# A change to a kernel

A Trainium2 kernel in raw Bass. Each change is traced through the code before it is run; then its result is given, and at the end why.

## The inputs

From the reference program:

~~~python
D_MODEL = 1024
BATCH = 1
SEQ = 256
DEPTH = 1
CHUNK = 64
D_MIX = D_MODEL
ATTN_HEADS = 8
ATTN_KV_HEADS = 2
HEAD_DIM = 64
ATTN_GROUP = ATTN_HEADS // ATTN_KV_HEADS
WINDOW = 128
WIN_CHUNKS = WINDOW // CHUNK
BAND = (WIN_CHUNKS + 1) * CHUNK
D_ATTN = ATTN_HEADS * HEAD_DIM
D_KV = ATTN_KV_HEADS * HEAD_DIM
POOL_WINDOWS = (2, 4, 8, 16)
POOL_GROUPS = len(POOL_WINDOWS)
D_POOL = D_MIX - D_ATTN
POOL_GROUP_DIM = D_POOL // POOL_GROUPS
D_IN = D_ATTN + 2 * D_KV + D_POOL
REL_BUCKETS = 32
REL_MAX_DIST = 128
PEER_KEYS = 128
PEER_EXPERTS = PEER_KEYS * PEER_KEYS
PEER_HEADS = 8
PEER_TOPK = 16
PEER_QDIM = 256
PEER_HALF = PEER_QDIM // 2
PEER_TOKEN_BLOCK = 128
EPS = 1e-6
NEG_INF = -1e30
N_HEADS = 8
HEAD_DIM_2 = D_MODEL // N_HEADS
ATTN_WIDTH = N_HEADS * HEAD_DIM_2
ROT_DIM = HEAD_DIM_2 // 4
ROPE_THETA = 500000.0
MOBA_BLOCK = 256
MOBA_TOPK = 3
Q_CHUNK = 32
LRU_WIDTH = D_MODEL
LRU_BLOCKS = 4
LRU_BLOCK_WIDTH = LRU_WIDTH // LRU_BLOCKS
CONV_WIDTH = 4
LRU_C = 8.0
def setup_inputs(seed=0):
    out = dict(first_inputs(seed))
    for name, value in second_inputs(seed + 1).items():
        if name != "x":
            out[name + "_2"] = value
    return out
def setup_inputs(seed=0):
    import zlib
    import numpy as np
    out = dict(_drawn_inputs(seed))
    spreads = {}
    factors = {'norm1_g': 3.441,
     'q_norm_g': 8.0,
     'k_norm_g': 8.0,
     'attn_sinks': 8.0,
     'pool_scale': 11.863,
     'norm2_g': 56.696,
     'b_rg_a_2': 64.0,
     'b_rg_i_2': 64.0,
     'rel_bias': 3.382,
     'attn_pre_norm_2': 6.232,
     'attn_post_norm_2': 32.027,
     'conv_b_2': 43.223,
     'mlp_pre_norm_2': 28.8,
     'mlp_post_norm_2': 33.855}
    for name, (base, spread) in spreads.items():
        noise = np.random.default_rng([zlib.crc32(name.encode()), seed]).standard_normal(out[name].shape)
        drawn = base * np.exp(spread * noise) if base else spread * noise
        out[name] = jnp.asarray(drawn.astype(out[name].dtype))
    for name, factor in factors.items():
        out[name] = (out[name] * factor).astype(out[name].dtype)
    return out
~~~

## The kernel

This version passes the check below. Parts that the changes do not touch are left out, as marked.

~~~python
import math
from contextlib import ExitStack
import numpy as np
import concourse.bass as bass
from concourse import mybir
F32 = mybir.dt.float32
F32R = mybir.dt.float32r
U32 = mybir.dt.uint32
ALU = mybir.AluOpType
ACT = mybir.ActivationFunctionType
AX = mybir.AxisListType.X
P = 128
SEQ = 256
NT = SEQ // P
D = 1024
NC_ = D // P
# ... lines 17 to 19 left out
HEADS = 8
KV = 2
HD = 64
QK_COLS = (HEADS + KV) * HD
CHUNK = 64
REL_LO = -(P + P - 1)
REL_N = 384
POOL_WINDOWS = (2, 4, 8, 16)
PAD = 16
PH = 8
TOPK = 16
# ... lines 31 to 36 stand in the diff
SPLIT = 4
# ... lines 38 to 46 stand in the diff
F_BA, F_BL, F_UP = 84, 92, 100
C_N1, C_PS, C_AP, C_CW, C_CB, C_BA, C_BI, C_LAM, C_MP, C_QG, C_END = 0, 8, 12, 20, 52, 60, 68, 76, 84, 92, 94
def bc(ap, axis, n):
    a = ap.unsqueeze(axis)
    shape = list(a.shape)
    shape[axis] = n
    return a.broadcast_to(shape)
# ... lines 54 to 57 left out
def build(nc, A, out):
    ctx = ExitStack()
    with ctx:
        def sb(name, shape, dt=F32):
            return ctx.enter_context(nc.sbuf_tensor(name, shape, dt))
        def sem(name):
            return ctx.enter_context(nc.semaphore(name))
        ps = ctx.enter_context(nc.psum_tensor("ps", [P, 8, 512], F32))
        def banks(b, n=1):
            return ps[:, b:b + n, :].rearrange("p b n -> p (b n)")
# ... lines 68 to 71 left out
        xT = sb("xT", [P, 2, NC_, SEQ], F32R)
        with nc.sbuf_tensor("arena", [P, 16384], F32) as arena:
            pass
        sb("arena_lower", [P, 12288])
        yT = sb("yT", [P, 2, NC_, SEQ], F32R)
        arena2 = sb("arena2", [P, 6144])
        bias = sb("bias", [P, HEADS, SEQ])
        causal = sb("causal", [P, SEQ])
        prob = sb("prob", [P, 3072])
        row_gain = sb("row_gain", [P, D])
        ident = sb("ident", [P, P])
        cols = sb("cols", [P, C_END])
# ... lines 84 to 89 left out
        eps_col = sb("eps_col", [P, 1])
        root = sb("root", [P, NT])
        rinv = sb("rinv", [P, NT])
        qk_ss = sb("qk_ss", [P, 2 * 10])
        qk_root = sb("qk_root", [P, 2 * 10])
        qk_inv = sb("qk_inv", [P, 2, 10])
# ... lines 96 to 109 left out
        qn = view(arena, 0, NT, 5, P)
        qk_sq = view(arena, 1280, NT, QK_COLS)
# ... lines 112 to 114 left out
        pdiff = view(arena, 5824, 4, SEQ)
        qT = view(arena, 6848, NT, 4, P)
        kT = view(arena, 7872, SEQ)
        v1 = view(arena, 8128, NT, KV, 2, HD)
        inv_cnt = view(arena, 9408, 4, SEQ)
        pool_w = view(arena, 10432, 4, P)
        qpT = view(prob, 2048, 2, 2, SEQ)
        rel_tab = view(arena, 10944, REL_N)
# ... lines 123 to 167 left out
        rel_dram = nc.dram_tensor("rel_scratch", (HEADS, REL_N), F32).ap()
        x_ld = [sem(f"x_ld{t}") for t in range(NT)]
        cols_ld, sinks_ld, pool_ld, row_ld, cst_ld, subk_ld = map(
            sem, ("cols_ld", "sinks_ld", "pool_ld", "row_ld", "cst_ld", "subk_ld"))
        rel_st, bias_ld, out_st = map(sem, ("rel_st", "bias_ld", "out_st"))
        w_ready = [sem(f"w_ready{i}") for i in range(RING)]
        w_used, w_hi, w_lo, rgw_ld = map(sem, ("w_used", "w_hi", "w_lo", "rgw_ld"))
        const_ready = sem("const_ready")
        spare_set = sem("spare_set")
        sq_done, root_done, inv_done = map(sem, ("sq_done", "root_done", "inv_done"))
        xn_done, tr_done, xT_act, xT_dve = map(sem, ("xn_done", "tr_done", "xT_act", "xT_dve"))
        rel_mm, rel_cp = sem("rel_mm"), sem("rel_cp")
        qksq_done, v1_done, qkms, qkroot, qkinv_s, qn_done = map(
# ... lines 181 to 188 stand in the diff
            sem, ("pT_done", "pT_evac", "pv_done", "aT_done", "aT_lo"))
        mix_added = sem("mix_added")
        spx, spa = sem("spx"), sem("spa")
        sc_done, sc_evac = sem("sc_done"), sem("sc_evac")
        tk = sem("tk")
        ex_done, gates_done = sem("ex_done"), sem("gates_done")
        uv_ready = [sem(f"uv_ready{i}") for i in range(GRING)]
        dots_done, gel_done, w_done, diag_made, v_used = map(
            sem, ("dots_done", "gel_done", "w_done", "diag_made", "v_used"))
        x2_done = sem("x2_done")
# ... lines 199 to 208 left out
        passed = {nc.gpsimd.engine: sem("passed_pool"), nc.vector.engine: sem("passed_dve")}
        block = ctx.enter_context(nc.Block())
        @block.sync
        def _(sp_):
            for t in range(NT):
                sp_.dma_start(x[:, t, :], A["x"][:, t, :]).then_inc(x_ld[t], 16)
            for n in range(RING):
                sp_.dma_start(ring[:, n, :], A["weights"][n]).then_inc(w_ready[n], 16)
            def next_weight(n):
# ... lines 218 to 230 stand in the diff
                    sp_.dma_start(pool_w[:], A["pool_w"]).then_inc(pool_ld, 16)
                if n == 10:
                    sp_.dma_start(row_gain[:], A["norm2_g"].broadcast_to([P, D])).then_inc(row_ld, 16)
                if n == 12:
                    sp_.dma_start(subk[:], A["subkeys"]).then_inc(subk_ld, 16)
            groups = (W_END - 4 * RING) // RING
            with sp_.Fori(0, groups) as j:
                for s in range(RING):
                    sp_.wait_ge(w_lo, j * RING + (3 * RING + s + 1))
                    sp_.dma_start(ring[:, s, :], A["weights"][RING * (j + 4) + s]).then_inc(w_ready[s], 16)
# ... lines 241 to 243 left out
        def _(pool):
# ... lines 245 to 256 left out
            def split_lo(n, i=None):
                if i is None:
                    pool.wait_ge(w_hi, n + 1)
                else:
                    hold(pool, w_hi, i * 8 + (n + 1))
                pool.tensor_tensor(w_hl[:, n % SPLIT, 1, :], ring[:, n % RING, :],
                                   w_hl[:, n % SPLIT, 0, :].bitcast(F32), ALU.subtract).then_inc(w_lo, 1)
# ... lines 264 to 268 left out
            def gather(h, c):
                n = h * SLOTS + c
                if n >= GRING:
                    pool.wait_ge(v_used, n - GRING + 1)
                pool.indirect_dma_start(uv_ring[:, n % GRING, :], None, A["peer_uv"],
                                        bass.IndirectOffsetOnAxis(idx_all[:, h, c:c + 1], 0))\
                    .then_inc(uv_ready[n % GRING], 16)
            for h in range(PH):
                for c in range(SLOTS):
# ... lines 278 to 286 stand in the diff
                for n in range(W_X2 + 8, W_X2 + 16):
                    split_lo(n, i)
        @block.scalar
        def _(act):
            act.dma_start(cols[:], A["cols"]).then_inc(cols_ld, 16)
            act.dma_start(onehot[:], A["onehot"]).then_inc(cst_ld, 16)
            act.dma_start(rel_sb[:], A["rel_bias"]).then_inc(cst_ld, 16)
            def square_sum(t, src):
                act.activation(xn[:, t, :], src, ACT.Square, accum_out=ssq[:, t:t + 1]).then_inc(sq_done, 1)
            def load_root_table():
                act.activation(root_spare[:], root_spare[:], ACT.Sqrt)
            def square_root(r, t):
                act.wait_ge(sq_done, norm_at(r, t) + 1 if r else 2)
                act.activation(root[:, t:t + 1], ssq[:, t:t + 1], ACT.Sqrt, bias=eps_col[:],
                               scale=1.0 / D).then_inc(root_done, 1)
            def split_hi(n, i=None, step=8):
                def at(value, scale):
                    return value if i is None else i * scale + value
                act.wait_ge(w_ready[n % RING], at(16 * (n // RING + 1), step // RING * 16))
                if n >= SPLIT:
                    act.wait_ge(w_used, at(n - SPLIT + 1, step))
                act.activation(w_hl[:, n % SPLIT, 0, :], ring[:, n % RING, :], ACT.Identity).then_inc(w_hi, 1)
            def evac_xT(k, t, gain, chunks=range(NC_)):
                for c in chunks:
                    if c % 4 == 0:
                        act.wait_ge(tr_done, 4 * k + 2 * t + c // 4 + 1)
                    i = act.activation(xT[:, 0, c, t * P:(t + 1) * P],
                                       banks(2 * t, 2)[:, c * P:(c + 1) * P], ACT.Identity,
                                       scale=1.0 if gain is None else cols[:, gain + c:gain + c + 1])
# ... lines 316 to 324 left out
                square_root(0, t)
            act.wait_ge(cols_ld, 16)
            split_hi(0)
# ... lines 328 to 357 stand in the diff
            def exponentials(b, tile=None):
                for t in range(NT):
                    act.wait_ge(negm_done, 2 * b + t + 1)
                    for h in range(HEADS):
                        i = act.activation(prob_view(t)[:, h, :], prob_view(t)[:, h, :], ACT.Exp,
                                           bias=negm[:, t, h:h + 1], accum_out=den[:, t, h:h + 1])
# ... lines 364 to 368 left out
            def evac_probT(b, groups=range(6)):
                for g in groups:
                    act.wait_ge(pT_done, 6 * b + g + 1)
                    act.copy(prob_group(b, g), banks(4 * b + g % 2)).then_inc(pT_evac, 1)
            def heads_out(t, kv):
                n = 2 * t + kv
                act.wait_ge(pv_done, n + 1)
                src = banks((2, 3, 0, 1)[n]).rearrange("p (c r n) -> p c r n", c=2, r=2)
                for r in range(2):
                    rows = slice(r * HD, (r + 1) * HD)
# ... lines 379 to 385 stand in the diff
            for n in range(W_OUT + AHEAD + 1, W_OUT + AHEAD + 4):
                split_hi(n)
            evac_probT(0, range(0, 2))
            split_hi(W_OUT + AHEAD + 4)
            for kv in range(KV):
                heads_out(0, kv)
# ... lines 392 to 422 left out
            def pair_weights(h, p):
# ... lines 424 to 427 left out
                for m in (n, n + 1):
                    if m >= GRING:
                        act.wait_ge(v_used, m - GRING + 1)
                    act.activation(diag[:, m % GRING, :], ident[:], ACT.Identity,
                                   scale=wts[:, m:m + 1]).then_inc(diag_made, 1)
# ... lines 433 to 440 left out
            for h in range(PH):
                for p in range(SLOTS // 2):
                    pair_weights(h, p)
                    late, step = divmod(2 * (h * SLOTS // 2 + p), SLOTS_PER_QUERY)
                    m = QUERIES_FIRST + late
                    if step == 0 and m < 2 * PH:
                        split_hi(W_PQ + m + AHEAD)
                    if step == SLOTS_PER_QUERY - 2 and m <= 2 * PH:
                        if m < 2 * PH:
# ... lines 450 to 456 stand in the diff
                    if h == PH - 1 and p == 0:
                        act.wait_ge(tk, topk_at(PH - 1, 0) + TOPK_STAGES)
                        act.dma_start(rope_cos, A["rope_cos"]).then_inc(cst_ld, 16)
# ... lines 460 to 471 left out
            for m in range(8):
                split_hi(W_X2 + m + AHEAD)
                act.wait_ge(w_used, W_X2 + m + 1)
                act.activation(xc[:, m, :], banks((F_X2 + m) % 2)[:, 0:SEQ], ACT.Identity,
                               scale=cols[:, C_CW + 24 + m:C_CW + 25 + m],
                               bias=cols[:, C_CB + m:C_CB + m + 1]).then_inc(proj_evac, 1)
            def swap_rows(n):
                act.wait_ge(proj_evac, F_QK2 + 8 * n + 8)
                half = ROT // 2
# ... lines 481 to 490 left out
            for f in range(16):
                dst, col = (Rg, C_BA) if f < 8 else (Ig, C_BI)
# ... lines 493 to 575 left out
        def _(dve):
# ... lines 577 to 587 left out
            def split_lo(pair, c, src):
                return dve.tensor_tensor(pair[:, 1, c, :], src, pair[:, 0, c, :].bitcast(F32), ALU.subtract)
            def evac_xT(k, t, gain, chunks=range(NC_)):
                for c in chunks:
                    if c % 4 == 0:
                        dve.wait_ge(xT_act, 4 * k + 2 * t + c // 4 + 1)
                    src = banks(2 * t, 2)[:, c * P:(c + 1) * P]
                    i = dve.scalar_tensor_tensor(out=xT[:, 1, c, t * P:(t + 1) * P], in0=src,
                                                 scalar=1.0 if gain is None else cols[:, gain + c:gain + c + 1],
                                                 in1=xT[:, 0, c, t * P:(t + 1) * P].bitcast(F32),
                                                 op0=ALU.mult, op1=ALU.subtract)
                    if c % 4 == 3:
                        i.then_inc(xT_dve, 1)
            lam = cols[:, C_LAM:C_LAM + 8]
            dve.wait_ge(cols_ld, 16)
# ... lines 603 to 610 stand in the diff
            for t in range(NT):
                rstd(0, t)
# ... lines 613 to 618 stand in the diff
                    count[0] += 1
                    i.then_inc(spx, 1)
                    dve.wait_ge(spx, count[0])
                dve.wait_ge(spa, 1)
                chain(dve.tensor_scalar(sp[:, 3, :], sp[:, 1, :], 2.0, None, ALU.add))
                chain(dve.reciprocal(sp[:, 4, :], sp[:, 3, :]))
                chain(dve.tensor_tensor(sp[:, 3, :], sp[:, 1, :], sp[:, 4, :], ALU.mult))
                chain(dve.tensor_tensor(sp[:, 4, :], sp[:, 3, :], sp[:, 3, :], ALU.mult))
                chain(dve.tensor_scalar(sp[:, 5, :], sp[:, 4, :], 1.0 / 19, 1.0 / 17, ALU.mult, ALU.add))
                for n in (15, 13, 11, 9, 7, 5, 3, 1):
                    chain(dve.tensor_tensor(sp[:, 6, :], sp[:, 5, :], sp[:, 4, :], ALU.mult))
                    chain(dve.tensor_scalar(sp[:, 5, :], sp[:, 6, :], 1.0 / n, None, ALU.add))
                chain(dve.tensor_tensor(sp[:, 6, :], sp[:, 5, :], sp[:, 3, :], ALU.mult))
                chain(dve.tensor_scalar(sp[:, 7, :], sp[:, 2, :], 0.0, None, ALU.max))
                chain(dve.scalar_tensor_tensor(out=sp[:, 5, :], in0=sp[:, 6, :], scalar=2.0, in1=sp[:, 7, :],
                                               op0=ALU.mult, op1=ALU.add))
                chain(dve.tensor_scalar(s8[:], sp[:, 5, :], -8.0, None, ALU.mult))
                chain(dve.tensor_scalar(s8n[:], sp[:, 5, :], 8.0, None, ALU.mult))
# ... lines 637 to 658 stand in the diff
            end = PAD + SEQ
            dve.tensor_tensor(sumA[:, :, 1:end], pp[:, :, 1:end], pp[:, :, 0:end - 1], ALU.add).then_inc(pool_step, 1)
            for n, (lo, w, src, dst) in enumerate(((3, 2, sumA, sumB), (7, 4, sumB, sumA), (15, 8, sumA, sumB))):
                dve.wait_ge(pool_step, n + 1)
                dve.tensor_tensor(dst[:, n + 1:, lo:end], src[:, n + 1:, lo:end], src[:, n + 1:, lo - w:end - w],
                                  ALU.add).then_inc(pool_step, 1)
            dve.wait_ge(pool_step, 4)
            for g in range(4):
                src = (sumA, sumB)[g % 2]
                dve.tensor_tensor(src[:, g, PAD:], src[:, g, PAD:], inv_cnt[:, g, :], ALU.mult).then_inc(pool_step, 1)
            dve.wait_ge(pool_step, 8)
# ... lines 670 to 686 stand in the diff
                    dve.tensor_tensor(mx[:, t, :], mx[:, t, :], sinks[:], ALU.max).then_inc(mx_step, 1)
                    dve.wait_ge(mx_step, 2 * t + 2)
                    dve.tensor_tensor(sinkm[:, t, :], sinks[:], mx[:, t, :], ALU.subtract)
                else:
                    dve.wait_ge(mx_step, 4 + t + 1)
                dve.tensor_scalar(negm[:, t, :], mx[:, t, :], -1.0, None, ALU.mult).then_inc(negm_done, 1)
            def probabilities(b, t):
                dve.wait_ge(exp_done, 2 * b + t + 1)
                if b == 0:
                    dve.tensor_tensor(den[:, t, :], den[:, t, :], esink[:, t, :], ALU.add).then_inc(den_step, 1)
                    dve.wait_ge(den_step, 2 * t + 1)
                dve.reciprocal(rden[:, t, :], den[:, t, :]).then_inc(den_step, 1)
                dve.wait_ge(den_step, 2 * t + 2 if b == 0 else 4 + t + 1)
                dve.tensor_tensor(prob_view(t), prob_view(t), bc(rden[:, t, :], 2, P * (t + 1)),
# ... lines 701 to 718 stand in the diff
                for kv in range(KV):
                    n = 2 * t + kv
                    dve.wait_ge(aT_done, n + 1)
                    src = banks((2, 3, 0, 1)[n]).rearrange("p (c r n) -> p c r n", c=2, r=2)
                    for r in range(2):
                        rows = slice(r * HD, (r + 1) * HD)
# ... lines 725 to 728 left out
            def mix_add(t):
                dve.tensor_tensor(x[:, t, :], x[:, t, :], banks(4 + 2 * t, 2), ALU.add).then_inc(mix_added, 1)
# ... lines 731 to 735 left out
            dve.wait_ge(w_used, W_OUT + 8)
            mix_add(1)
            rstd(1, 1)
# ... lines 739 to 745 stand in the diff
                lanes = [(2 * t + half, t, half) for t in tiles for half in range(2)]
                if stage == 0:
                    dve.wait_ge(sc_evac, h + 1)
                    i = dve.tensor_copy(scw[:, rs], sc_all[:, h, :].rearrange("p (r n) -> p r n", r=4)[:, rs])
                else:
                    dve.wait_ge(tk, topk_at(h, tiles[0]) + stage)
# ... lines 752 to 807 left out
            def make_gates(h, tiles=(0, 1)):
                ts = slice(tiles[0], tiles[-1] + 1)
                n = gates_at(h, tiles[-1])
                dve.wait_ge(ex_done, tiles[0] + 1 if h == 0 else (h + 1) * NT)
                dve.reciprocal(exr[:, h % 2, ts], exs[:, h % 2, ts]).then_inc(gt_step, 1)
                dve.wait_ge(gt_step, n)
# ... lines 814 to 824 stand in the diff
                for c in (2 * p, 2 * p + 1):
                    n = h * SLOTS + c
                    u = uv_ring[:, n % GRING, 0:D]
                    dve.wait_ge(uv_ready[n % GRING], 16 * (n // GRING + 1))
                    dve.tensor_tensor_reduce(u, u, xn[:, c // TOPK, :], 1.0, 0.0, ALU.mult, ALU.add,
                                             acts[:, n:n + 1]).then_inc(dots_done, 1)
                    topk_steps(h, c)
            def pair_weights(h, p):
# ... lines 833 to 835 left out
                dve.tensor_tensor(wts[:, n:n + 2], gates[:, h % 2, 2 * p:2 * p + 2], gel[:, n:n + 2],
                                  ALU.mult).then_inc(w_done, 1)
            def add_experts(t):
                dve.wait_ge(v_used, PH * SLOTS - (NT - 1 - t) * TOPK)
                dve.tensor_tensor(x[:, t, :], x[:, t, :], banks(2 + 2 * t, 2), ALU.add).then_inc(x2_done, 1)
# ... lines 841 to 846 stand in the diff
                    pair_weights(h, p)
                    if h == 0 and p == 4:
# ... lines 849 to 851 left out
                    if h == PH - 1 and p == 11:
                        rstd(2, 0)
# ... lines 854 to 859 stand in the diff
            rstd(2, 1)
            normalised(1)
            evac_xT(2, 1, C_AP)
            for m in range(8):
                for back in (1, 2, 3):
                    if back == 1:
                        dve.wait_ge(proj_evac, F_X2 + m + 1)
# ... lines 867 to 872 left out
            for n in range(2):
                rows = projT[0:ROT, 8 * n:8 * n + 8, :]
                dve.wait_ge(swap_ld[n], 32)
                dve.tensor_tensor(swapped[n], swapped[n], bc(rope_sin, 1, 8), ALU.mult).then_inc(rope_step, 1)
                dve.tensor_tensor(rows, rows, bc(rope_cos, 1, 8), ALU.mult).then_inc(rope_step, 1)
                dve.wait_ge(rope_step, 2 * n + 2)
                dve.tensor_tensor(rows, rows, swapped[n], ALU.add).then_inc(rope_done, 1)
            dve.wait_ge(rope_done, 2)
            def g_out(m):
                dve.wait_ge(w_used, W_G2 + m + 1)
                dve.tensor_copy(projT[:, 24 + m, :], banks((F_G2 + m) % 2)[:, 0:SEQ]).then_inc(g_evac, 1)
# ... lines 884 to 890 stand in the diff
                g_out(m)
            for t in range(NT):
                probabilities(1, t)
            dve.wait_ge(w_used, W_V2 + 8)
            dve.tensor_copy(v2[:, 1, :], banks(6, 2)).then_inc(v2_dve, 1)
            dve.wait_ge(a_done, 8)
            dve.tensor_tensor(a_sq, a_buf, a_buf, ALU.mult).then_inc(lru_step, 1)
# ... lines 898 to 963 left out
        def _(pe):
            def transposes(k, t):
                pe.wait_ge(xn_done, 2 * k + t + 1)
                for c in range(NC_):
                    i = pe.transpose(banks(2 * t, 2)[:, c * P:(c + 1) * P],
                                     xn[:, t, c * P:(c + 1) * P], ident[:])
                    if c % 4 == 3:
                        i.then_inc(tr_done, 1)
# ... lines 972 to 974 left out
            def matmul3(dst, lhs, rhs, start, stop):
                pe.matmul(dst, lhs[0], rhs[0], start=start, stop=False)
                pe.matmul(dst, lhs[0], rhs[1], start=False, stop=False)
                return pe.matmul(dst, lhs[1], rhs[0], start=False, stop=stop)
            def parts(pair, *where):
                return [pair[(slice(None), k) + where] for k in range(2)]
            def product(f, n, rhs, wait, turn=None):
                w = weight(n, turn)
                wait()
                for c in range(NC_):
                    i = matmul3(banks(f % 2)[:, 0:SEQ], parts(w, slice(c * P, (c + 1) * P)), rhs(c),
                                c == 0, c == NC_ - 1)
                i.then_inc(w_used, 1)
            xTc = lambda c: parts(xT, c, slice(None))
            def fresh_xTc(k):
                def chunk(c):
                    if c % 2 == 0:
                        pe.wait_ge(xT_dve, 4 * k + 2 + c // 4 + 1)
                    return xTc(c)
                return chunk
            yTc = lambda c: parts(yT, c, slice(None))
            evacuated = lambda f, turn=None: (lambda: pe.wait_ge(
                proj_evac, f - 1 if turn is None else turn * 8 + (f - 1)))
            def row_product(n, lhs, first, last):
                w = weight(n)
                for t in range(NT):
                    for half in range(2):
                        i = matmul3(banks(4 + 2 * t + half), lhs(t), parts(w, slice(half * 512, (half + 1) * 512)),
                                    first, last)
                i.then_inc(w_used, 1)
            def row_products_by_tile(weights, lhs, ready):
                for t in range(NT):
                    for n, (w_at, chunk) in enumerate(weights):
                        w = weight(w_at)
                        ready(chunk, t)
                        for half in range(2):
                            i = matmul3(banks(4 + 2 * t + half), lhs(chunk, t),
                                        parts(w, slice(half * 512, (half + 1) * 512)), False, n == len(weights) - 1)
                        if t == 1:
                            i.then_inc(w_used, 1)
# ... lines 1015 to 1079 stand in the diff
                    if g >= 2:
                        pe.wait_ge(pT_evac, 6 * b + g - 1)
                    for n in range(4):
                        i = pe.transpose(banks(4 * b + g % 2)[:, n * P:(n + 1) * P],
# ... lines 1084 to 1093 stand in the diff
                    i = pe.matmul(banks((2, 3, 0, 1)[2 * t + kv]), v1[:, kt, kv].rearrange("p a d -> p (a d)"),
                                  prob_group(0, g), start=kt == 0, stop=kt == t)
                i.then_inc(pv_done, 1)
            prob_transposes(0, range(0, 2))
            for kv in range(KV):
                values(0, kv)
# ... lines 1100 to 1126 left out
            for h in range(PH):
                for c in range(SLOTS):
# ... lines 1129 to 1135 left out
                    late, step = divmod(n, SLOTS_PER_QUERY)
# ... lines 1137 to 1166 left out
            def g_product(m):
                product(F_G2 + m, W_G2 + m, xTc,
                        evacuated(F_G2 + m) if m < 2 else (lambda: pe.wait_ge(g_evac, m - 1)))
# ... lines 1170 to 1172 left out
            for t in range(NT):
                k = P * (t + 1)
                for h in range(HEADS):
                    i = pe.matmul(banks(2 if t == 0 else 4, 2 * (t + 1))[:, h * k:(h + 1) * k],
                                  projT[:, h, t * P:(t + 1) * P], projT[:, 8 + h, 0:k], start=True, stop=True)
# ... lines 1178 to 1184 stand in the diff
                product(F_GATES + m, W_GATES + m, xTc,
                        evacuated(F_GATES + m) if m >= 2 else (lambda: pe.wait_ge(g_evac, 6 + m + 1)))
            pe.wait_ge(v2_act, 1)
            pe.wait_ge(v2_dve, 1)
            prob_transposes(1)
            for n, b in enumerate((2, 3, 6, 7)):
# ... lines 1191 to 1241 left out
def feature_tiles(w):
    k, n = w.shape
    return w.reshape(k // P, P, n // P, P).transpose(2, 1, 0, 3).reshape(n // P, P, k)
def kernel(**inputs):
# ... lines 1246 to 1248 left out
    w_in = g["w_in"][0]
    w2 = g["w_in_2"][0]
    rg = [g[n][0].reshape(2, 2, 2, P, 2, P).transpose(0, 3, 1, 2, 4, 5).reshape(2, P, 1024)
          for n in ("w_rg_a_2", "w_rg_i_2")]
    up = feature_tiles(g["w_mlp_up_2"][0])
# ... lines 1254 to 1262 stand in the diff
        feature_tiles(w2[:, 0:2048]),
        feature_tiles(w2[:, 4096:5120]),
        w2[:, 2048:3072].reshape(8, P, D),
        feature_tiles(w2[:, 5120:7168]),
        feature_tiles(g["w_branch_attn_2"][0]),
# ... lines 1268 to 1273 left out
    cols = [column("norm1_g"), column("pool_scale"), column("attn_pre_norm_2"), column("conv_w_2"),
# ... lines 1275 to 1310 left out
~~~

## The check

Each version is built for the chip and then run in the instruction-level simulator with its race detector on. The run must end, and the outputs must be finite and agree with the reference within bounds. A version can fail by a data race, a semaphore race, a deadlock, NaN or inf, wrong values, a read of memory that it has not written, or a refusal by the build. The simulator fills memory that was never written with NaN and refuses most reads of bytes that still belong to an earlier tile.

## Change 1, to the kernel above

~~~diff
--- before.py
+++ after.py
@@ -31,6 +31,7 @@
 NKEYS = 128
 SLOTS = NT * TOPK
 TOPK_STAGES = 17
+STAGES_FIRST = 10
 ROT = 32
 HD2 = 128
 RING = 4
@@ -38,9 +39,10 @@
 AHEAD = 3
 QUERIES_FIRST = 8
 SLOTS_PER_QUERY = 6
-SPLIT_FIRST = 29
+SPLIT_FIRST = 27
+SPLIT_NEXT = 29
 GRING = 8
-W_Q, W_KV, W_P, W_OUT, W_PQ = 0, 4, 6, 10, 18
+W_P, W_Q, W_KV, W_OUT, W_PQ = 0, 4, 8, 10, 18
 W_X2, W_QK2, W_G2, W_V2, W_GATES = 34, 42, 58, 66, 74
 W_BA, W_BL, W_OUT2, W_MLP, W_END = 90, 98, 106, 114, 178
 F_P, F_PQ, F_X2, F_QK2, F_RG, F_G2, F_GATES = 0, 4, 20, 28, 44, 60, 68
@@ -181,8 +183,8 @@
             sem, ("qksq_done", "v1_done", "qkms", "qkroot", "qkinv_s", "qn_done"))
         rg_done, proj_evac, gated_evac = map(sem, ("rg_done", "proj_evac", "gated_evac"))
         qkT_done, qkT_evac = sem("qkT_done"), sem("qkT_evac")
-        pool_step, pdiff_done, pool_mm, pool_evac = map(
-            sem, ("pool_step", "pdiff_done", "pool_mm", "pool_evac"))
+        pool_step, pdiff_done, pool_mm, pool_evac, pool_lo = map(
+            sem, ("pool_step", "pdiff_done", "pool_mm", "pool_evac", "pool_lo"))
         s_done, s_evac, mx_step, negm_done, exp_done, den_step, p_done = map(
             sem, ("s_done", "s_evac", "mx_step", "negm_done", "exp_done", "den_step", "p_done"))
         pT_done, pT_evac, pv_done, aT_done, aT_lo = map(
@@ -218,13 +220,14 @@
                 sp_.wait_ge(w_lo, n - RING + 1)
                 sp_.dma_start(ring[:, n % RING, :], A["weights"][n]).then_inc(w_ready[n % RING], 16)
             sp_.dma_start(sinks[:], A["sinks"].broadcast_to([P, HEADS])).then_inc(sinks_ld, 16)
-            sp_.wait_ge(rel_cp, 1)
-            sp_.dma_start(rel_dram, rel_tab[0:HEADS, :]).then_inc(rel_st, 16)
-            sp_.wait_ge(rel_st, 16)
-            sp_.dma_start(bias[:], bass.AP(tensor=rel_dram.tensor, offset=1,
-                                           ap=[[1, P], [REL_N, HEADS], [1, SEQ]])).then_inc(bias_ld, 16)
             for n in range(RING, 4 * RING):
                 next_weight(n)
+                if n == 5:
+                    sp_.wait_ge(rel_cp, 1)
+                    sp_.dma_start(rel_dram, rel_tab[0:HEADS, :]).then_inc(rel_st, 16)
+                    sp_.wait_ge(rel_st, 16)
+                    sp_.dma_start(bias[:], bass.AP(tensor=rel_dram.tensor, offset=1,
+                                                   ap=[[1, P], [REL_N, HEADS], [1, SEQ]])).then_inc(bias_ld, 16)
                 if n == 6:
                     sp_.dma_start(inv_cnt.rearrange("p a b -> p (a b)"),
                                   A["inv_cnt"].broadcast_to([P, 4 * SEQ])).then_inc(pool_ld, 16)
@@ -278,9 +281,12 @@
                     if c == 0 or (h == 0 and c == TOPK):
                         pool.wait_ge(tk, topk_at(h, c // TOPK) + TOPK_STAGES)
                     gather(h, c)
+                    if h == 0 and c == GRING - 1:
+                        for n in range(SPLIT_FIRST, SPLIT_NEXT):
+                            split_lo(n)
                     late = (h * SLOTS + c - GRING) / SLOTS_PER_QUERY
-                    if late in range(W_X2 - SPLIT_FIRST + AHEAD):
-                        split_lo(SPLIT_FIRST + int(late))
+                    if late in range(W_X2 - SPLIT_NEXT + AHEAD):
+                        split_lo(SPLIT_NEXT + int(late))
             for n in range(W_X2 + AHEAD, W_X2 + 8):
                 split_lo(n)
             with pool.Fori(0, (W_END - W_X2) // 8 - 1) as i:
@@ -328,30 +334,37 @@
             evac_xT(0, 0, C_N1)
             split_hi(1)
             evac_xT(0, 1, C_N1)
-            for n in range(2, W_P + AHEAD):
-                split_hi(n)
-            act.wait_ge(w_used, W_KV + 2)
-            for t in range(NT):
-                act.activation(qk_sq[:, t, 0:512], banks(4 + t), ACT.Square).then_inc(qksq_done, 1)
-                act.activation(qk_sq[:, t, 512:640], banks(6 + t)[:, 0:P], ACT.Square).then_inc(qksq_done, 1)
-            for t in range(NT):
-                for half in range(2):
-                    i = act.copy(v1[:, t, :, half, :],
-                                 banks(6 + t)[:, P:2 * P].rearrange("p (k d) -> p k d", d=HD))
-                i.then_inc(v1_done, 1)
-            act.wait_ge(qkms, 1)
-            act.activation(qk_root[:], qk_ss[:], ACT.Sqrt, bias=eps_col[:], scale=1.0 / HD).then_inc(qkroot, 1)
+            split_hi(2)
             for g in range(4):
                 split_hi(W_P + g + AHEAD)
                 act.wait_ge(w_used, W_P + g + 1)
                 evac_proj(F_P + g, pp[:, g, PAD:]).then_inc(proj_evac, 1)
-            for t in range(NT):
-                act.wait_ge(qkT_done, t + 1)
-                act.activation(qT[:, t].rearrange("p a b -> p (a b)"), banks(2 + t), ACT.Identity,
-                               scale=cols[:, C_QG:C_QG + 1]).then_inc(qkT_evac, 1)
+            for n in range(W_Q + AHEAD, W_OUT + AHEAD):
+                split_hi(n)
+            for g in range(4):
+                act.wait_ge(pool_mm, g // 2 * 2 + 2)
+                act.activation(yT[:, 0, 4 + g, :], banks(4 + g // 2)[:, g % 2 * SEQ:(g % 2 + 1) * SEQ], ACT.Identity,
+                               scale=cols[:, C_PS + g:C_PS + g + 1]).then_inc(pool_evac, 1)
+            act.wait_ge(w_used, W_KV + 2)
+            for t in range(NT):
+                act.activation(qk_sq[:, t, 0:512], banks(2 + t), ACT.Square).then_inc(qksq_done, 1)
+                act.activation(qk_sq[:, t, 512:640], banks(t)[:, 0:P], ACT.Square).then_inc(qksq_done, 1)
+            for t in range(NT):
+                for half in range(2):
+                    i = act.copy(v1[:, t, :, half, :], banks(t)[:, P:2 * P].rearrange("p (k d) -> p k d", d=HD))
+                i.then_inc(v1_done, 1)
+            act.wait_ge(qkms, 1)
+            act.activation(qk_root[:], qk_ss[:], ACT.Sqrt, bias=eps_col[:], scale=1.0 / HD).then_inc(qkroot, 1)
+            split_hi(W_OUT + AHEAD)
+            act.wait_ge(qkT_done, 1)
+            act.activation(qT[:, 0].rearrange("p a b -> p (a b)"), banks(2), ACT.Identity,
+                           scale=cols[:, C_QG:C_QG + 1]).then_inc(qkT_evac, 1)
+            act.wait_ge(qkT_done, 2)
+            act.activation(kT[:], banks(0)[:, 0:SEQ], ACT.Identity,
+                           scale=cols[:, C_QG + 1:C_QG + 2]).then_inc(qkT_evac, 1)
             act.wait_ge(qkT_done, 3)
-            act.activation(kT[:], banks(4)[:, 0:SEQ], ACT.Identity,
-                           scale=cols[:, C_QG + 1:C_QG + 2]).then_inc(qkT_evac, 1)
+            act.activation(qT[:, 1].rearrange("p a b -> p (a b)"), banks(3), ACT.Identity,
+                           scale=cols[:, C_QG:C_QG + 1]).then_inc(qkT_evac, 1)
             def prob_view(t):
                 k = P * (t + 1)
                 return prob[:, 1024 * t:1024 * t + HEADS * k].rearrange("p (h k) -> p h k", h=HEADS)
@@ -379,7 +392,6 @@
                     i = act.activation(yT[rows, 0, 2 * kv:2 * kv + 2, t * P:(t + 1) * P], src[rows, :, r, :],
                                        ACT.Identity)
                 i.then_inc(aT_done, 1)
-            split_hi(W_OUT + AHEAD)
             act.wait_ge(spx, 2)
             act.activation(sp[:, 1, :], sp[:, 0, :], ACT.Exp).then_inc(spa, 1)
             exponentials(0)
@@ -450,7 +462,7 @@
                             query(m)
                         if late and m % 2 == 0:
                             scores_out(m // 2 - 1)
-                    if h == 0 and p == 3:
+                    if h == 0 and p == 1:
                         gate_exps(0, range(1, 2))
                     if h < PH - 1 and p == 11:
                         gate_exps(h + 1)
@@ -603,8 +615,6 @@
             dve.tensor_scalar(sp[:, 2, :], lam, -1.0, None, ALU.mult).then_inc(spx, 1)
             dve.wait_ge(spx, 1)
             dve.tensor_tensor(sp[:, 0, :], lam, sp[:, 2, :], ALU.min).then_inc(spx, 1)
-            dve.wait_ge(rel_mm, 1)
-            dve.tensor_copy(rel_tab[0:HEADS, :], banks(7)[0:HEADS, 0:REL_N]).then_inc(rel_cp, 1)
             dve.wait_ge(x_ld[1], 16)
             dve.tensor_tensor_reduce(xn[:, 1, :], x[:, 1, :], x[:, 1, :], 1.0, 0.0, ALU.mult, ALU.add,
                                      ssq[:, 1:2]).then_inc(sq_done, 1)
@@ -613,6 +623,8 @@
                 normalised(t)
             for t in range(NT):
                 evac_xT(0, t, C_N1)
+            dve.wait_ge(rel_mm, 1)
+            dve.tensor_copy(rel_tab[0:HEADS, :], banks(7)[0:HEADS, 0:REL_N]).then_inc(rel_cp, 1)
             def softplus():
                 count = [2]
                 def chain(i):
@@ -637,22 +649,6 @@
             dve.wait_ge(bias_ld, 16)
             dve.memset(bias[0:CHUNK, :, 0:CHUNK], NEG)
             dve.memset(bias[CHUNK:P, :, 3 * CHUNK:], NEG).then_inc(const_ready, 1)
-            dve.wait_ge(qksq_done, 4)
-            dve.tensor_reduce(qk_ss[:], qk_sq.rearrange("p t (h d) -> p (t h) d", d=HD), AX, ALU.add)\
-               .then_inc(qkms, 1)
-            dve.wait_ge(qkroot, 1)
-            dve.reciprocal(qk_inv.rearrange("p t h -> p (t h)"), qk_root[:]).then_inc(qkinv_s, 1)
-            dve.wait_ge(qkinv_s, 1)
-            dve.wait_ge(v1_done, 2)
-            for t in range(NT):
-                for kv in range(KV):
-                    dve.tensor_tensor(qn[:, t, 0:4, kv * HD:(kv + 1) * HD],
-                                      banks(4 + t)[:, kv * 256:(kv + 1) * 256].rearrange("p (j d) -> p j d", d=HD),
-                                      bc(qk_inv[:, t, 4 * kv:4 * kv + 4], 2, HD), ALU.mult).then_inc(qn_done, 1)
-            for t in range(NT):
-                dve.tensor_tensor(qn[:, t, 4, :].rearrange("p (k d) -> p k d", d=HD),
-                                  banks(6 + t)[:, 0:P].rearrange("p (k d) -> p k d", d=HD),
-                                  bc(qk_inv[:, t, 8:10], 2, HD), ALU.mult).then_inc(qn_done, 1)
             dve.wait_ge(pool_ld, 32)
             dve.wait_ge(proj_evac, 4)
             dve.wait_ge(const_ready, 4)
@@ -670,17 +666,40 @@
             for g in range(4):
                 dve.tensor_tensor(pdiff[:, g, :], (sumA, sumB)[g % 2][:, g, PAD:], pp[:, g, PAD:],
                                   ALU.subtract).then_inc(pdiff_done, 1)
+            for g in range(4):
+                dve.wait_ge(pool_evac, g + 1)
+                dve.scalar_tensor_tensor(out=yT[:, 1, 4 + g, :], in0=banks(4 + g // 2)[:, g % 2 * SEQ:(g % 2 + 1) * SEQ],
+                                         scalar=cols[:, C_PS + g:C_PS + g + 1], in1=yT[:, 0, 4 + g, :].bitcast(F32),
+                                         op0=ALU.mult, op1=ALU.subtract).then_inc(pool_lo, 1)
+            dve.wait_ge(qksq_done, 4)
+            dve.tensor_reduce(qk_ss[:], qk_sq.rearrange("p t (h d) -> p (t h) d", d=HD), AX, ALU.add)\
+               .then_inc(qkms, 1)
+            dve.wait_ge(qkroot, 1)
+            dve.reciprocal(qk_inv.rearrange("p t h -> p (t h)"), qk_root[:]).then_inc(qkinv_s, 1)
+            dve.wait_ge(qkinv_s, 1)
+            def q_scaled(t):
+                for kv in range(KV):
+                    dve.tensor_tensor(qn[:, t, 0:4, kv * HD:(kv + 1) * HD],
+                                      banks(2 + t)[:, kv * 256:(kv + 1) * 256].rearrange("p (j d) -> p j d", d=HD),
+                                      bc(qk_inv[:, t, 4 * kv:4 * kv + 4], 2, HD), ALU.mult).then_inc(qn_done, 1)
+            q_scaled(0)
+            dve.wait_ge(v1_done, 2)
+            for t in range(NT):
+                dve.tensor_tensor(qn[:, t, 4, :].rearrange("p (k d) -> p k d", d=HD),
+                                  banks(t)[:, 0:P].rearrange("p (k d) -> p k d", d=HD),
+                                  bc(qk_inv[:, t, 8:10], 2, HD), ALU.mult).then_inc(qn_done, 1)
+            q_scaled(1)
             def prob_view(t):
                 k = P * (t + 1)
                 return prob[:, 1024 * t:1024 * t + HEADS * k].rearrange("p (h k) -> p h k", h=HEADS)
-            def scores_in(b, t, scale, add):
+            def scores_in(b, t, src, part, scale, add):
                 k = P * (t + 1)
-                src = banks(2 if t == 0 else 4, 2 * (t + 1)).rearrange("p (h k) -> p h k", h=HEADS)
-                dve.wait_ge(s_done, 2 * b + t + 1)
-                dve.scalar_tensor_tensor(out=prob_view(t), in0=src, scalar=scale, in1=add(SEQ - k),
-                                         op0=ALU.mult, op1=ALU.add).then_inc(s_evac, 1)
+                dve.scalar_tensor_tensor(out=prob_view(t)[:, part], in0=src.rearrange("p (h k) -> p h k", k=k),
+                                         scalar=scale, in1=add(SEQ - k), op0=ALU.mult, op1=ALU.add).then_inc(s_evac, 1)
+            def scores_at(b, t):
+                return t + 1 + (t + 1) // 2 if b == 0 else t + 4
             def maxima(b, t):
-                dve.wait_ge(s_evac, 2 * b + t + 1)
+                dve.wait_ge(s_evac, scores_at(b, t))
                 dve.tensor_reduce(mx[:, t, :], prob_view(t), AX, ALU.max).then_inc(mx_step, 1)
                 if b == 0:
                     dve.wait_ge(mx_step, 2 * t + 1)
@@ -701,18 +720,11 @@
                                   ALU.mult).then_inc(p_done, 1)
             dve.wait_ge(const_ready, 7)
             dve.wait_ge(sinks_ld, 16)
-            for t in range(NT):
-                scores_in(0, t, HD ** -0.5, lambda off: bias[:, :, SEQ - 1 - off::-1])
-                maxima(0, t)
-            for g in range(4):
-                dve.wait_ge(pool_mm, g // 2 * 2 + 2)
-                dve.tensor_scalar(yT[:, 0, 4 + g, :], banks(g // 2)[:, g % 2 * SEQ:(g % 2 + 1) * SEQ],
-                                  cols[:, C_PS + g:C_PS + g + 1], None, ALU.mult).then_inc(pool_evac, 1)
-            for g in range(4):
-                dve.wait_ge(pool_evac, g + 1)
-                dve.scalar_tensor_tensor(out=yT[:, 1, 4 + g, :], in0=banks(g // 2)[:, g % 2 * SEQ:(g % 2 + 1) * SEQ],
-                                         scalar=cols[:, C_PS + g:C_PS + g + 1], in1=yT[:, 0, 4 + g, :].bitcast(F32),
-                                         op0=ALU.mult, op1=ALU.subtract).then_inc(pool_evac, 1)
+            for n, (t, part) in enumerate(((0, slice(0, 8)), (1, slice(0, 4)), (1, slice(4, 8)))):
+                dve.wait_ge(s_done, n + 1)
+                scores_in(0, t, banks(n % 2 * 2, 2), part, HD ** -0.5, lambda off: bias[:, part, SEQ - 1 - off::-1])
+                if n != 1:
+                    maxima(0, t)
             for t in range(NT):
                 probabilities(0, t)
             for t in range(NT):
@@ -739,7 +751,6 @@
             normalised(1, with_gain=True)
             for t in range(NT):
                 evac_xT(1, t, None)
-            softplus()
             def topk_stage(h, stage, tiles=(0, 1)):
                 ts = slice(tiles[0], tiles[-1] + 1)
                 rs = slice(2 * tiles[0], 2 * tiles[-1] + 2)
@@ -814,11 +825,11 @@
                 dve.tensor_tensor(gates[:, h % 2, :].rearrange("p (t k) -> p t k", t=NT)[:, ts], ex[:, h % 2, ts],
                                   bc(exr[:, h % 2, ts], 2, TOPK), ALU.mult).then_inc(gates_done, 1)
             def topk_steps(h, c):
-                if h == 0 and c <= TOPK_STAGES // 2:
-                    for stage in range(2 * c, min(2 * c + 2, TOPK_STAGES)):
-                        topk_stage(0, stage, (1,))
+                late = TOPK_STAGES - STAGES_FIRST
+                if h == 0 and c < late:
+                    topk_stage(0, STAGES_FIRST + c, (1,))
                 elif h < PH - 1:
-                    stage = c if h else c - TOPK_STAGES // 2 - 1
+                    stage = c if h else c - late
                     if stage < TOPK_STAGES:
                         topk_stage(h + 1, stage)
             def expert_dots(h, p):
@@ -841,6 +852,8 @@
             for stage in range(TOPK_STAGES):
                 topk_stage(0, stage, (0,))
             make_gates(0, (0,))
+            for stage in range(STAGES_FIRST):
+                topk_stage(0, stage, (1,))
             for h in range(PH):
                 for p in range(SLOTS // 2):
                     expert_dots(h, p)
@@ -854,6 +867,8 @@
                         normalised(0)
                     if h == PH - 1 and p in (13, 14):
                         evac_xT(2, 0, C_AP, range(4 * (p - 13), 4 * (p - 12)))
+                    if h == 4 and p == 12:
+                        softplus()
                 if h < PH - 1:
                     make_gates(h + 1)
             add_experts(1)
@@ -884,7 +899,9 @@
             for m in range(6):
                 g_out(m)
             for t in range(NT):
-                scores_in(1, t, HD2 ** -0.5, lambda off: bc(causal[:, off:], 1, HEADS))
+                dve.wait_ge(s_done, 3 + t + 1)
+                scores_in(1, t, banks(2 if t == 0 else 4, 2 * (t + 1)), slice(0, 8), HD2 ** -0.5,
+                          lambda off: bc(causal[:, off:], 1, HEADS))
             for t in range(NT):
                 maxima(1, t)
             for m in (6, 7):
@@ -1015,65 +1032,75 @@
                     if t == 0:
                         i.then_inc(sums_done, 1)
             rows_of_yT = lambda c, t: parts(yT, c, slice(t * P, (t + 1) * P))
+            pe.wait_ge(const_ready, 6)
+            for t in range(NT):
+                transposes(0, t)
             pe.wait_ge(cst_ld, 32)
             pe.matmul(banks(7)[0:HEADS, 0:REL_N], rel_sb[:], onehot[:], start=True, stop=True).then_inc(rel_mm, 1)
-            pe.wait_ge(const_ready, 6)
-            for t in range(NT):
-                transposes(0, t)
-            pe.wait_ge(rel_cp, 1)
+            for g in range(4):
+                product(F_P + g, W_P + g, fresh_xTc(0) if g == 0 else xTc, evacuated(F_P + g) if g >= 2 else (lambda: None))
             for n in range(4):
                 w = weight(W_Q + n)
                 for cc in range(2):
                     c = 2 * n + cc
-                    if cc == 0:
-                        pe.wait_ge(xT_dve, 2 + n // 2 + 1)
                     for t in range(NT):
-                        i = matmul3(banks(4 + t), parts(xT, c, slice(t * P, (t + 1) * P)),
+                        i = matmul3(banks(2 + t), parts(xT, c, slice(t * P, (t + 1) * P)),
                                     parts(w, slice(cc * 512, (cc + 1) * 512)), c == 0, c == 7)
                 i.then_inc(w_used, 1)
+            pe.wait_ge(proj_evac, 4)
             for n in range(2):
                 w = weight(W_KV + n)
                 for cc in range(4):
                     c = 4 * n + cc
                     for t in range(NT):
-                        i = matmul3(banks(6 + t)[:, 0:SEQ], parts(xT, c, slice(t * P, (t + 1) * P)),
+                        i = matmul3(banks(t)[:, 0:SEQ], parts(xT, c, slice(t * P, (t + 1) * P)),
                                     parts(w, slice(cc * SEQ, (cc + 1) * SEQ)), c == 0, c == 7)
                 i.then_inc(w_used, 1)
-            for g in range(4):
-                product(F_P + g, W_P + g, xTc, evacuated(F_P + g) if g >= 2 else (lambda: None))
-            for t in range(NT):
-                pe.wait_ge(qn_done, 2 * t + 2)
+                if n == 0:
+                    pe.wait_ge(pool_ld, 32)
+                    for g in range(4):
+                        pe.wait_ge(pdiff_done, g + 1)
+                        pe.matmul(banks(4 + g // 2)[:, g % 2 * SEQ:(g % 2 + 1) * SEQ], pool_w[:, g, :], pdiff[:, g, :],
+                                  start=True, stop=True).then_inc(pool_mm, 1)
+            def pool_rows(n):
+                row_product(W_OUT + n, lambda t: parts(yT, 4 + n, slice(t * P, (t + 1) * P)), n == 0, False)
+            pe.wait_ge(pool_lo, 4)
+            pe.wait_ge(rel_cp, 1)
+            for n in range(2):
+                pool_rows(n)
+            def q_transposes(t):
                 for j in range(4):
                     i = pe.transpose(banks(2 + t)[:, j * P:(j + 1) * P], qn[:, t, j, :], ident[:])
                 i.then_inc(qkT_done, 1)
+            pe.wait_ge(qn_done, 2)
+            q_transposes(0)
+            pe.wait_ge(qn_done, 4)
+            for t in range(NT):
+                i = pe.transpose(banks(0)[:, t * P:(t + 1) * P], qn[:, t, 4, :], ident[:])
+            i.then_inc(qkT_done, 1)
             pe.wait_ge(qn_done, 6)
-            for t in range(NT):
-                i = pe.transpose(banks(4)[:, t * P:(t + 1) * P], qn[:, t, 4, :], ident[:])
-            i.then_inc(qkT_done, 1)
+            q_transposes(1)
+            def scores(t, kv, dst):
+                k = P * (t + 1)
+                for j in range(4):
+                    i = pe.matmul(dst[:, j * k:(j + 1) * k], qT[kv * HD:(kv + 1) * HD, t, j, :],
+                                  kT[kv * HD:(kv + 1) * HD, 0:k], start=True, stop=True)
+                return i
+            pe.wait_ge(qkT_evac, 2)
+            scores(0, 0, banks(0))
+            scores(0, 1, banks(1)).then_inc(s_done, 1)
             pe.wait_ge(qkT_evac, 3)
-            pe.wait_ge(v1_done, 2)
-            for t in range(NT):
-                k = P * (t + 1)
-                for kv in range(KV):
-                    for j in range(4):
-                        dst = banks(2 if t == 0 else 4, 2 * (t + 1))
-                        h = 4 * kv + j
-                        i = pe.matmul(dst[:, h * k:(h + 1) * k], qT[kv * HD:(kv + 1) * HD, t, j, :],
-                                      kT[kv * HD:(kv + 1) * HD, 0:k], start=True, stop=True)
-                i.then_inc(s_done, 1)
-            for g in range(4):
-                pe.wait_ge(pdiff_done, g + 1)
-                if g == 0:
-                    pe.wait_ge(proj_evac, 4)
-                    pe.wait_ge(pool_ld, 32)
-                pe.matmul(banks(g // 2)[:, g % 2 * SEQ:(g % 2 + 1) * SEQ], pool_w[:, g, :], pdiff[:, g, :],
-                          start=True, stop=True).then_inc(pool_mm, 1)
+            scores(1, 0, banks(2, 2)).then_inc(s_done, 1)
+            pool_rows(2)
+            pe.wait_ge(s_evac, 1)
+            scores(1, 1, banks(0, 2)).then_inc(s_done, 1)
+            pool_rows(3)
             def prob_view(t):
                 k = P * (t + 1)
                 return prob[:, 1024 * t:1024 * t + HEADS * k].rearrange("p (h k) -> p h k", h=HEADS)
             GROUPS = [(0, 0, 0), (0, 0, 1), (1, 0, 0), (1, 0, 1), (1, 1, 0), (1, 1, 1)]
             def prob_transposes(b, groups=range(6)):
-                pe.wait_ge(s_evac, 2 * b + 2)
+                pe.wait_ge(s_evac, 2 * b + 3)
                 for g in groups:
                     t, kt, hh = GROUPS[g]
                     pe.wait_ge(p_done, 2 * b + t + 1)
@@ -1084,10 +1111,6 @@
                                          prob_view(t)[:, 4 * hh + n, kt * P:(kt + 1) * P], ident[:])
                     i.then_inc(pT_done, 1)
                 pe.wait_ge(pT_evac, 6 * b + groups[-1] + 1)
-            pe.wait_ge(s_evac, 2)
-            pe.wait_ge(pool_evac, 8)
-            for n in range(4):
-                row_product(W_OUT + n, lambda t: parts(yT, 4 + n, slice(t * P, (t + 1) * P)), n == 0, False)
             def values(t, kv):
                 for kt in range(t + 1):
                     g = GROUPS.index((t, kt, kv))
@@ -1178,7 +1201,7 @@
                 i.then_inc(s_done, 1)
             for m in range(6, 8):
                 g_product(m)
-            pe.wait_ge(s_evac, 4)
+            pe.wait_ge(s_evac, 5)
             for c in range(NC_):
                 row_product(W_V2 + c, lambda t: parts(xT, c, slice(t * P, (t + 1) * P)), c == 0, c == 7)
             for m in range(8):
@@ -1254,9 +1277,9 @@
     down = g["w_mlp_down_2"][0].reshape(32, P, D)
     mlp = [t for i in range(4) for t in (up[8 * i:8 * i + 8], down[8 * i:8 * i + 8])]
     stream = [
+        feature_tiles(w_in[:, 768:1280]),
         w_in[:, 0:512].reshape(4, 2, P, 512).transpose(0, 2, 1, 3).reshape(4, P, 1024),
         w_in[:, 512:768].reshape(2, 4, P, 256).transpose(0, 2, 1, 3).reshape(2, P, 1024),
-        feature_tiles(w_in[:, 768:1280]),
         g["w_out"][0].reshape(8, P, D)[[4, 5, 6, 7, 0, 1, 2, 3]],
         feature_tiles(g["peer_wq"][0]),
         feature_tiles(w2[:, 3072:4096]),
~~~

### Trace

1. Hunks in order.
- Constants: `STAGES_FIRST = 10`, `SPLIT_FIRST` 29→27, `SPLIT_NEXT = 29`; `W_P, W_Q, W_KV = 0, 4, 8`.
- Semaphores: `pool_lo` added.
- SP: the rel_dram and bias DMAs move behind weight 5.
- Pool: splits 27 and 28 move after gather 7.
- ACT prologue: P products first, Q/K in banks 0-3, pool evacuation in banks 4-5, qT/kT order.
- ACT: `split_hi(13)` moved; `gate_exps(0, range(1, 2))` moved from p 3 to p 1.
- DVE: `rel_cp` after evac_xT; the pool chain before the Q/K normalisation; scores in three parts; softplus at h 4, p 12; top-k stages respaced.
- PE: new order, new banks, three `s_done` counts.
- Stream: the `768:1280` tiles lead.

2. Weight order. The stream is now four P tiles, four Q tiles, two KV tiles, then w_out. That is indices 0-3, 4-7, 8-9 and 10 on, which matches the constants and the PE's order of use. Closed.

3. Do ACT's splits starve? `split_hi(2)`, then splits 3..6 inside the P loop: split 4 needs `w_used` 1, already waited for at g=0; split 6 needs 3. Splits 7..12 follow, and split 12 needs `w_used` 9. The PE gives 9 at the end of KV n=0, before it waits for `pdiff_done`. Split 8 needs 5, given by Q n=0. ACT then waits for `pool_mm` 2, which the PE gives after `pdiff_done` 1 and 2. DVE's pdiff needs `bias_ld`, `pool_ld` 32 and `proj_evac` 4, none of which depends on ACT's pool evacuation. Split 13 needs `w_used` 10, and ACT has waited for `W_KV + 2` = 10. No cycle.

4. Can SP hang at n == 5? It waits for `rel_cp`, which DVE gives after `evac_xT(0, ...)`. That needs ACT's evacuations and only weights 0 and 1 for the splits in front, both loaded in the initial ring. `pool_w` and `inv_cnt` follow at n == 6, where `w_lo` 3 needs only split 2. Closed.

5. Bank 7. The rel matmul follows the transposes, which use banks 0-3. DVE copies bank 7 and raises `rel_cp`. The PE next writes bank 7 in `pool_rows(0)`, behind `pe.wait_ge(rel_cp, 1)`. Closed.

6. Banks 0-3. P products use banks 0 and 1; `fresh_xTc(0)` waits for `xT_dve` 3, then 4 at c=4, so tile 0's readers of banks 0-1 are finished. Q writes banks 2-3 after that same 4. KV writes banks 0-1 behind `proj_evac` 4. Each is ordered.

7. Q/K normalisation. ACT squares banks 2, 0, 3, 1 and then copies v from banks 0 and 1. DVE's `q_scaled(0)` runs before its `v1_done` wait but reads bank 2, and only after `qkroot`, which follows v1 in ACT's strict FIFO; banks 0-1 come after `v1_done` 2. `qn_done` goes 2 (q tile 0), 4 (both k tiles), 6 (q tile 1). The PE transposes into bank 2 at 2, bank 0 at 4, bank 3 at 6. Each wait covers both the qn data and the bank's last DVE read.

8. Evacuation order: ACT takes qT[0] at `qkT_done` 1, kT at 2, qT[1] at 3, matching the PE's order. `scores(0, ...)` waits for `qkT_evac` 2, so kT and qT[0] exist and bank 0 has been read; bank 1's last reader was behind `qn_done` 4. `scores(1, 0, banks(2, 2))` waits for 3. `scores(1, 1, banks(0, 2))` waits for `s_evac` 1, by which DVE has read banks 0-1.

9. Score counts. DVE's n = 0, 1, 2 wait for `s_done` 1, 2, 3 and read banks 0, 2, 0 by `n % 2 * 2`. `scores_at(0, 0)` = 1, `scores_at(0, 1)` = 2 + 1 = 3, then 4 and 5 for b=1. The later waits read `3 + t + 1`, `2 * b + 3` and 5, so all shift by one. Shapes: t=0 covers 8 × 128 over two banks; each half of t=1 covers 4 × 256 over two banks. `part` in the lambda is called in its own iteration. Closed.

10. Does anything disturb the open accumulation in banks 4-7? pool_rows 0..3 start there after `pool_lo` 4, so the pool products in banks 4-5 have been read. Scores use banks 0-3, prob_transposes 0-1, values (2, 3, 0, 1). No intrusion.

11. Pool evacuation on two engines. ACT reads bank 4 at g=0, raises `pool_evac` 1, and goes on to g=1, also bank 4 (columns 256:512). DVE waits only for `pool_evac` 1 and reads bank 4, columns 0:256. Can these overlap? Yes, nothing orders them; g=2 and g=3 in bank 5 do the same. The Trainium skill's PSUM page says ScalarE and VectorE reads of one bank and quadrant at once collide, even at disjoint columns. No bytes are written by either, so no value depends on the order in a byte-level model; a detector that counts read pairs per bank would report it. This stays open as the chief risk. The yT half DVE reads, `yT[:, 0, 4 + g, :]`, is ordered by the same count.

12. Pool splits. Before the gathers `w_lo` reaches 27 if the omitted loop ends at `SPLIT_FIRST`. First queries use weights 18..25 and the next, m=8, uses 26. Weight 27 needs 28, given after gather 7; gathers 0..7 need no `v_used`. At c=8, late = 0 gives split 29, up to 36 at late = 7; `range(W_X2 + AHEAD, ...)` resumes at 37. No gap and no repeat.

13. Top-k. Tile 1 of head 0 runs stages 0..9 up front, then 10 + c for c = 0..6; head 1 runs stage c - 7 for c = 7..23. All 17 run once, in the same order.

14. `gate_exps` at p == 1. Suspicion: ACT blocks on `tk` before `pair_weights(0, 2)`, while DVE at p=2 waits inside its own `pair_weights` for ACT's gelu. By then DVE has run c=0..5, stages up to 15, that is 16 of 17. A wait for all 17 would be a cycle; a wait for 16 or fewer passes. The body of `gate_exps` is left out. Exponentials need the top scores, and Pool is shown waiting for `TOPK_STAGES` to get indices, but that does not settle the count.

15. Softplus at h 4, p 12. ACT's Exp still waits for `spx` 2 and raises `spa`; DVE's chain counts from 2 and waits on itself. The lines that place `sp` and use `s8` are left out; the h 4 position still precedes the gate phases. Nothing printed breaks.

16. Arena. qn 0-1280, qk_sq to 2560, pdiff 5824-6848, qT to 7872, kT to 8128, v1 to 8640, inv_cnt from 9408, rel_tab from 10944: these stay disjoint, so moving pool before Q/K overwrites none of them.

17. Weighing. Every printed count closes. The riskiest new accesses are the unordered ACT and DVE reads of banks 4 and 5, where no byte is written and `pe.wait_ge(pool_lo, 4)` holds the next writer; second is the unseen `tk` count of step 14. Neither is a certain failure under the printed lines, so the forecast is a pass, with a bank conflict as the first alternative.

Verdict before the run: it passes the check (chance of passing: 63 in 100).

### Result

The version failed with a data race.

~~~text
PsumBankConflict: PSUM bank conflict (core 0): DVE READ(ps) and the earlier Activation READ(ps) both use PSUM bank 4, partitions 0-31, and nothing orders them: the earlier instruction is Activation instruction #42 and engine DVE is only synchronized with Activation instructions through #41.
Prior Instruction I-1400 : ACT Activation wait:S[pool_mm]>=2 out=[dt.float32r@yT_set+1280:[[4096, 128], [1, 256]]] in=[dt.float32@ps_set+2304:[[4096, 128], [1, 256]], 0, dt.float32@cols_set+9:[[94, 128], [1, 1]], 0] func=ActivationFunctionType.Identity  update:S[pool_evac]++1
Current Instruction I-3284 : DVE TensorScalarPtr wait:S[pool_evac]>=1 out=[dt.float32r@yT_set+3072:[[4096, 128], [1, 256]]] in=[dt.float32@ps_set+2048:[[4096, 128], [1, 256]], dt.float32@cols_set+8:[[94, 128], [1, 1]], dt.float32@yT_set+1024:[[4096, 128], [1, 256]]] op0=AluOpType.mult reverse0=False op1=AluOpType.subtract reverse1=False apply_transpose=False is_tensor_scalar_addr=False is_scalar_tensor_tensor=True is_tensor_tensor_scan=False negate_second_output=False  update:S[pool_lo]++1
~~~

## Trying a fix

Step 11 found this. ACT's I-1400, g=1, reads bank 4 at 2304; DVE's I-3284, g=0, reads it at 2048 after `pool_evac` 1, which covers Activation #41 only. Each DVE read needs both ACT reads of its bank: counts 2, 2, 4, 4, also covering bank 5.

~~~diff
--- before.py
+++ after.py
@@ -668,5 +668,5 @@
                                   ALU.subtract).then_inc(pdiff_done, 1)
             for g in range(4):
-                dve.wait_ge(pool_evac, g + 1)
+                dve.wait_ge(pool_evac, g // 2 * 2 + 2)
                 dve.scalar_tensor_tensor(out=yT[:, 1, 4 + g, :], in0=banks(4 + g // 2)[:, g % 2 * SEQ:(g % 2 + 1) * SEQ],
                                          scalar=cols[:, C_PS + g:C_PS + g + 1], in1=yT[:, 0, 4 + g, :].bitcast(F32),
~~~

At count 2 ACT has left bank 4, and at 4 it has left bank 5. ACT raises both without needing `pool_lo`, so no cycle forms, and `pe.wait_ge(pool_lo, 4)` still holds the next writer behind every read. The printed accesses to banks 0-3 stay ordered. The remaining risk is the left-out count in `gate_exps` at p == 1: a wait for all 17 stages would likely deadlock, and this race may have hidden it. Chance of passing: 77 in 100.

The patched version passed the check.

The pass confirms that counts 2, 2, 4, 4 remove the conflict in both banks, and that step 14's deadlock does not occur in the simulator; the patched version was not run on a chip. The patch cures the fault and gives up only the overlap of both engines on one bank; DVE on bank 4 beside ACT on bank 5 remains. In the cause, "covers Activation #41 only" should read through #41.

## Why change 1 failed

The Trainium skill's PSUM page gives the rule: ScalarE and VectorE reads of one bank and quadrant at the same time, even at disjoint columns, raise `PSUM_COLLISION`, and the readers mostly get wrong data. A run on a chip could therefore go wrong too. Before the change DVE did both the evacuation and the low-part step, so all these reads were one engine's.

The trace in hindsight. Step 11 reached the exact pair, quoted the bank rule, and answered "nothing orders them". It kept the finding as the chief risk but discounted it, because "No bytes are written by either, so no value depends on the order in a byte-level model". The printed check names a data race and a race detector, and nowhere says that the detector tracks only bytes; the PSUM page counts read against read as a collision that returns wrong data. That made a reported conflict the likelier outcome before the run.

Step 17 repeated the error by ranking the unordered reads as not certain and forecasting a pass. Its "Every printed count closes" is false: the waits for `pool_evac` 1 at g=0 and 3 at g=2 leave ACT's second read of bank 4 and of bank 5 unordered.

In step 14 the suspicion about the `tk` count was rightly left open. The patched version changes none of those lines and passed, so no such deadlock occurred in its simulator run.

Step 8 checked the last readers of banks 0 and 1 bank by bank, which is the standard that step 11 should have applied.

To carry over. When a change splits the evacuation of a shared PSUM bank between ScalarE and VectorE, compare each wait's count with the other engine's last access to that bank and quadrant, reads included, and not only with the access that produced the bytes.
